# A change to a kernel

A Trainium2 kernel in raw Bass. Each change is traced through the code before it is run; then its result is given, and at the end why.

## The inputs

From the reference program:

~~~python
D_MODEL = 2048
BATCH = 1
SEQ = 512
DEPTH = 1
DEC_BATCH = 8
DEC_SEQ = 8
PAST_LEN = 4096
PAGE_SIZE = 128
H_RET = 4
DK_RET = 128
DV_RET = 256
H_GLA = 4
DK_GLA = 128
DV_GLA = 256
GLA_RANK = 16
GLA_TEMP = 16.0
D_MIX = H_RET * DV_RET + H_GLA * DV_GLA
CHUNK = 64
ROPE_BASE = 10000.0
PEER_HEADS = 8
PEER_NKEYS = 128
PEER_DQ = 256
PEER_TOPK = 16
PEER_BLOCK = 128
N_EXPERTS = PEER_NKEYS * PEER_NKEYS
EPS = 1e-6
IN_SPLITS = (H_RET * DK_RET, H_RET * DK_RET, H_RET * DV_RET, H_RET * DV_RET,
             H_GLA * DK_GLA, H_GLA * DK_GLA, H_GLA * DV_GLA, H_GLA * DV_GLA, GLA_RANK)
D_IN = sum(IN_SPLITS)
IN_CUTS = tuple(int(c) for c in np.cumsum(IN_SPLITS)[:-1])
kernel_name = "hymba_retnet_gla_peer_step"
_drawn_inputs = setup_inputs
def setup_inputs(seed: int = 0) -> dict:
    key = jax.random.key(seed)
    ks = jax.random.split(key, 20)
    n = jax.random.normal
    f32 = jnp.float32
    return {
        "x_prompt": n(ks[0], (BATCH, SEQ, D_MODEL), f32),
        "x_sample": n(ks[1], (DEC_BATCH, DEC_SEQ, D_MODEL), f32),
        "state_ret": 0.5 * n(ks[2], (DEPTH, DEC_BATCH, H_RET, DK_RET, DV_RET), f32),
        "state_gla": 0.5 * n(ks[3], (DEPTH, DEC_BATCH, H_GLA, DK_GLA, DV_GLA), f32),
        "w_norm_mix": 1.0 + 0.01 * n(ks[4], (DEPTH, D_MODEL), f32),
        "w_in": n(ks[5], (DEPTH, D_MODEL, D_IN), f32) * D_MODEL ** -0.5,
        "w_gla_a2": n(ks[6], (DEPTH, GLA_RANK, H_GLA * DK_GLA), f32) * GLA_RANK ** -0.5,
        "b_gla_a": 0.1 * n(ks[7], (DEPTH, H_GLA * DK_GLA), f32),
        "gn_ret_w": 1.0 + 0.01 * n(ks[8], (DEPTH, H_RET, DV_RET), f32),
        "gn_ret_b": 0.01 * n(ks[9], (DEPTH, H_RET, DV_RET), f32),
        "gn_gla_w": 1.0 + 0.01 * n(ks[10], (DEPTH, H_GLA, DV_GLA), f32),
        "w_out": n(ks[11], (DEPTH, D_MIX, D_MODEL), f32) * D_MIX ** -0.5,
        "w_norm_ffn": 1.0 + 0.01 * n(ks[12], (DEPTH, D_MODEL), f32),
        "w_pq": n(ks[13], (DEPTH, D_MODEL, PEER_HEADS * PEER_DQ), f32) * D_MODEL ** -0.5,
        "sub_keys1": n(ks[14], (DEPTH, PEER_HEADS, PEER_NKEYS, PEER_DQ // 2), f32) * (PEER_DQ // 2) ** -0.5,
        "sub_keys2": n(ks[15], (DEPTH, PEER_HEADS, PEER_NKEYS, PEER_DQ // 2), f32) * (PEER_DQ // 2) ** -0.5,
        "u_tab": n(ks[16], (DEPTH, N_EXPERTS, D_MODEL), f32) * D_MODEL ** -0.5,
        "v_tab": 0.5 * n(ks[17], (DEPTH, N_EXPERTS, D_MODEL), f32),
        "w_norm_final": 1.0 + 0.01 * n(ks[18], (D_MODEL,), f32),
    }
def setup_inputs(seed=0):
    import zlib
    import numpy as np
    out = dict(_drawn_inputs(seed))
    spreads = {}
    factors = {'gn_ret_w': 131.441,
     'gn_ret_b': 123.162,
     'gn_gla_w': 130.406,
     'w_norm_final': 182.834,
     'w_norm_ffn': 34.981}
    for name, (base, spread) in spreads.items():
        noise = np.random.default_rng([zlib.crc32(name.encode()), seed]).standard_normal(out[name].shape)
        drawn = base * np.exp(spread * noise) if base else spread * noise
        out[name] = __import__('jax').numpy.asarray(drawn.astype(out[name].dtype))
    for name, factor in factors.items():
        out[name] = (out[name] * factor).astype(out[name].dtype)
    return out
~~~

## The kernel

This version passes the check below. Parts that the changes do not touch are left out, as marked.

~~~python
from contextlib import ExitStack
import numpy as np
import concourse.bass as bass
from concourse import mybir
F32 = mybir.dt.float32
F32R = mybir.dt.float32r
U32 = mybir.dt.uint32
ALU = mybir.AluOpType
ACT = mybir.ActivationFunctionType
AX = mybir.AxisListType
P = 128
D = 2048
KT = D // P
SEQ, NSEQ, LSEQ = 512, 8, 8
NSMP = NSEQ * LSEQ
TILES = SEQ // P + 1
PTILES = TILES - 1
TP = TILES * P
PAST = 4096
EPS = 1e-6
H, DK, DV = 4, 128, 256
RANK, TEMP = 16, 16.0
PROJ = 2 * (2 * H * DK + 2 * H * DV)
NB = 512
KQ = 4
QR, KR, VR, GR, QG, KG, VG, GG = 0, 512, 1024, 2048, 3072, 3584, 4096, 5120
SUB, BLK = 8, 32
LOG_A_MIN = -20.0
EXP_MAX = 80.0
HEADS, NKEYS, TOPK, DQ = 8, 128, 16, 128
HK = HEADS * TOPK
DENSE0 = P
ND = PTILES * P - P + NSMP
GT = 32
NG = ND // GT
CH = 4
NCH = NKEYS // CH
DS = D // 512
UB = 8
ROUTE_B = TILES
GATE_B = NG // 2
GATHER_B = NKEYS // UB - ROUTE_B - GATE_B
GAMMA = [1.0 - 2.0 ** (-5 - h) for h in range(H)]
def wait(eng, sem, value):
    if not (isinstance(value, int) and value <= 0):
        eng.wait_ge(sem, value)
class Steps:
    def __init__(self, eng, sem):
        self.eng, self.sem, self.base, self.n, self.offset = eng, sem, 0, 0, 0
    def __call__(self, ins):
        self.n += 1
        ins.then_inc(self.sem, 1)
    def wait(self):
# ... lines 54 to 59 stand in the diff
    return ap.unsqueeze(axis).broadcast_to(shape)
class Alloc:
    def __init__(self, nc, ctx, name):
        self.nc, self.ctx, self.name, self.sems = nc, ctx, name, []
        ctx.callback(self.clear)
    def clear(self):
        for sem in self.sems:
            self.nc.gpsimd.sem_clear(sem)
        self.nc.all_engine_barrier()
    def sb(self, name, shape, dt=F32):
        return self.ctx.enter_context(self.nc.sbuf_tensor(f"{self.name}_{name}", shape, dt))
    def ps(self, name, shape):
        return self.ctx.enter_context(self.nc.psum_tensor(f"{self.name}_{name}", shape, F32))
    def sem(self, name):
        self.sems.append(self.ctx.enter_context(self.nc.semaphore(f"{self.name}_{name}")))
        return self.sems[-1]
    def gpsimd_dma_sem(self, name):
        return self.nc.alloc_semaphore(f"{self.name}_{name}")
def newton_rsqrt(nc, dve, out, mean, root, tmp):
    dve(nc.vector.reciprocal(out, root))
    dve.wait()
    dve(nc.vector.tensor_tensor(tmp, out, out, ALU.mult))
    dve.wait()
    dve(nc.vector.tensor_tensor(tmp, tmp, mean, ALU.mult))
    dve.wait()
    dve(nc.vector.tensor_scalar(tmp, tmp, -0.5, 1.5, ALU.mult, ALU.add))
    dve.wait()
    dve(nc.vector.tensor_tensor(out, out, tmp, ALU.mult))
    dve.wait()
class Weights:
    def __init__(self, nc, ctx, name, dram, small=None):
        self.dram = dram
        self.raw = [ctx.enter_context(nc.sbuf_tensor(f"{name}_raw{s}", [P, KT // KQ, NB], F32)) for s in range(KQ)]
        self.raw_in = [ctx.enter_context(nc.semaphore(f"{name}_raw_in{s}")) for s in range(KQ)]
        self.sems, self.small = list(self.raw_in), None
        if small is not None:
            self.small_dram = small
            self.small = ctx.enter_context(nc.sbuf_tensor(f"{name}_small", [P, KT * P], F32))
            self.small_in = ctx.enter_context(nc.semaphore(f"{name}_small_in"))
            self.sems.append(self.small_in)
    def load_first(self, sp):
        if self.small is not None:
            sp.dma_start(self.small[:], self.small_dram.rearrange("p k n -> p (k n)")).then_inc(self.small_in, 16)
        for q in range(KQ):
            sp.dma_start(self.raw[q][:], self.dram[0, q]).then_inc(self.raw_in[q], 16)
def norm_transpose(nc, name, hi, lo, ident_dram, src, ahead, norm=None, row=None):
    with ExitStack() as ctx:
        a = Alloc(nc, ctx, name)
        X = a.sb("x", [P, TILES, D])
        ident = a.sb("ident", [P, P])
        if norm is not None:
            weight, junk = a.sb("weight", [P, D]), a.sb("junk", [P, D])
            xn = [a.sb(f"xn{s}", [P, D]) for s in range(2)]
            ss, mean, root, rstd, tmp = (a.sb(s, [P, TILES]) for s in ("ss", "mean", "root", "rstd", "tmp"))
        bank = [a.ps(f"t{b}", [P, 4, P]) for b in range(8)]
        x_in = [a.sem(f"x_in{t}") for t in range(TILES)]
        ident_in, weight_in, squared, meaned, rooted, normed = (
            a.sem(s) for s in ("ident_in", "weight_in", "squared", "meaned", "rooted", "normed"))
        turned, hi_done, lo_done, stored, dstep = (a.sem(s) for s in ("turned", "hi_done", "lo_done", "stored", "dstep"))
        block = ctx.enter_context(nc.Block())
# ... lines 120 to 126 stand in the diff
                sp.dma_start(row, xn[0][:]).then_inc(stored, 16)
                sp.wait_ge(stored, 16)
        @block.scalar
        def _(act):
            act.dma_start(ident[:], ident_dram).then_inc(ident_in, 16)
            if norm is not None:
                act.dma_start(weight[:], norm.partition_broadcast(P)).then_inc(weight_in, 16)
# ... lines 134 to 146 stand in the diff
                if t > 0:
                    split_hi(t - 1)
            split_hi(TILES - 1)
        @block.vector
# ... lines 151 to 174 stand in the diff
                    scale(t)
                if t > 0:
                    split_lo(t - 1)
            split_lo(TILES - 1)
        @block.tensor
        def _(pe):
            pe.wait_ge(ident_in, 16)
            for t in range(TILES):
                if norm is not None:
# ... lines 184 to 198 stand in the diff
        a.sems.extend(weights.sems)
# ... lines 200 to 216 stand in the diff
        block = ctx.enter_context(nc.Block())
        @block.sync
        def _(sp):
            def load(blk, q):
                sp.wait_ge(lo_done, KQ * (blk - 1) + q + 1)
                sp.dma_start(raw[q][:], weights.dram[blk, q]).then_inc(raw_in[q], 16)
            with sp.Fori(1, blocks) as blk:
                for q in range(KQ):
# ... lines 225 to 232 stand in the diff
                act.wait_ge(raw_in[q], 16 * (blk + 1))
                if q < KQ - 1:
                    wait(act, unit_done, (KQ - 1) * (blk - 1) + q + 1)
                else:
# ... lines 237 to 251 stand in the diff
                for t in range(TILES):
                    load_residual(0, t)
            if small is not None:
                act.wait_ge(weights.small_in, 16)
                nc.scalar.copy(sparts[0], weights.small[:]).then_inc(small_hi, 1)
            for q in range(KQ - 1):
                split_hi(0, q)
            if small is not None:
# ... lines 260 to 268 stand in the diff
            with act.Fori(1, blocks - 1) as blk:
                for q in range(1, KQ):
                    split_hi(blk, q)
                split_hi(blk + 1, 0)
                evacuate(blk)
            for q in range(1, KQ):
                split_hi(blocks - 1, q)
            evacuate(blocks - 1)
            for t in range(TILES):
                act.wait_ge(stored[t], 16 * blocks)
            if small is not None:
                act.wait_ge(small_stored, 16)
        @block.vector
        def _(vec):
# ... lines 283 to 325 stand in the diff
                    pe.wait_ge(lo_done, KQ * blk + q + 1)
                    for t in range(TILES):
                        if q == 0:
                            wait(pe, staged, TILES * (blk - 1) + t + 1)
                        tok = slice(t * P, (t + 1) * P)
                        for k in range(ks):
# ... lines 332 to 337 stand in the diff
                            last.then_inc(bank_done, 1)
                    if q < KQ - 1:
                        last.then_inc(unit_done, 1)
            products(0)
            with pe.Fori(1, blocks) as blk:
                products(blk)
def mixer(nc, name, c, proj, alr_dram, w_a2, gn, states, new_states, mix):
    W = 4 * P
    with ExitStack() as ctx:
        a = Alloc(nc, ctx, name)
        qk_r = a.sb("qk_r", [P, 8, DK])
        v_r = a.sb("v_r", [P, H, DV])
        g_r = a.sb("g_r", [P, H * DV])
        qk_g = a.sb("qk_g", [P, 8, DK])
        v_g = a.sb("v_g", [P, H, DV])
        g_g = a.sb("g_g", [P, H * DV])
        parts = [(qk_r, QR), (v_r, VR), (g_r, GR), (qk_g, QG), (v_g, VG), (g_g, GG)]
        ident = a.sb("ident", [P, P])
        rope = a.sb("rope", [P, TILES, 2, DK // 2])
        mask_r = a.sb("mask_r", [P, H, P])
        mask_rs = a.sb("mask_rs", [NSMP, H, NSMP])
        qdec = a.sb("qdec", [P, H, P])
        qdec_s = a.sb("qdec_s", [P, H, NSMP])
        kdec = a.sb("kdec", [P, H])
        kdec_s = a.sb("kdec_s", [NSMP, H])
        causal = a.sb("causal", [P, P])
        causal_s = a.sb("causal_s", [NSMP, NSMP])
        keep = a.sb("keep", [P, W])
        keep_s = a.sb("keep_s", [P, H * NSMP])
        seq_cols = a.sb("seq_cols", [P, NSEQ, NSMP])
# ... lines 368 to 374 stand in the diff
                  (seq_cols, c["seq_cols"]), (seq_rows, c["seq_rows"]), (wa2, w_a2)]
        rot = a.sb("rot", [P, 8, DK])
        ra = a.sb("ra", [P, 8, DK // 2])
        rb = a.sb("rb", [P, 8, DK // 2])
        kd = a.sb("kd", [P, H, DK])
        qT = a.sb("qT", [P, H, P])
        kT = a.sb("kT", [P, H, P])
        qdT = a.sb("qdT", [P, H, P])
        at_r = a.sb("at_r", [P, H, P])
        at_g = a.sb("at_g", [P, H, P])
        at_gs = a.sb("at_gs", [NSMP, H, NSMP])
        S_r = a.sb("S_r", [P, H, DV])
        S_g = a.sb("S_g", [P, H, DV])
        stats = a.sb("stats", [P, H, 6])
        mv = a.sb("mv", [P, H, 2])
        var = a.sb("var", [P, H])
        root = a.sb("root", [P, H])
        rstd = a.sb("rstd", [P, H])
        tmp = a.sb("tmp", [P, H])
# ... lines 394 to 410 left out
        part_in = [a.sem(f"part_in{n}") for n in range(6)]
        const_in, alr_in, ones_set, zeros_set = (a.sem(s) for s in ("const_in", "alr_in", "ones_set", "zeros_set"))
        (rotated, k_decayed, r_turned, r_copied, q_decayed, r_scored, r_masked, r_out, r_states, r_stepped,
         r_var, r_root, r_silu, r_mixed) = (a.sem(s) for s in (
             "rotated", "k_decayed", "r_turned", "r_copied", "q_decayed", "r_scored", "r_masked", "r_out", "r_states",
             "r_stepped", "r_var", "r_root", "r_silu", "r_mixed"))
        (z_made, z_log, args_made, decays_made, g_turned, g_weighted, g_scored, g_masked, g_out, kl_turned, kl_copied,
         g_states, g_stepped, g_squared, g_var, g_root, g_silu, g_mixed) = (a.sem(s) for s in (
# ... lines 419 to 423 left out
        q_masked, k_masked, seq_states, seq_stepped = (a.sem(s) for s in ("q_masked", "k_masked", "seq_states", "seq_stepped"))
        final_out, dstep, astep = a.sem("final_out"), a.sem("dstep"), a.sem("astep")
        block = ctx.enter_context(nc.Block())
        def rows(t):
            return P if not (isinstance(t, int) and t == PTILES) else NSMP
        def seg(t, kind):
# ... lines 430 to 433 left out
            at = 0
# ... lines 435 to 443 left out
        def _(sp):
            for tile_, src in consts:
                sp.dma_start(tile_[:], src).then_inc(const_in, 16)
# ... lines 447 to 449 left out
            sp.dma_start(alr[0:RANK, :], alr_dram).then_inc(alr_in, 16)
            def load(t, n, used, count):
# ... lines 452 to 456 left out
                sp.dma_start(flat[0:R, :], proj[bass.ds(t * P, R), col:col + 1024]).then_inc(part_in[n], 16)
# ... lines 458 to 468 left out
            for n in range(2):
                S = (S_r, S_g)[n]
                sp.wait_ge((r_stepped, g_stepped)[n], PTILES)
# ... lines 472 to 474 left out
        def _(pool):
# ... lines 476 to 479 left out
            def store_mix(t, group):
                pool.wait_ge((r_mixed, g_mixed)[group], t + 1)
                pool.dma_start(mix[bass.ds(t * P, P), group * 1024:(group + 1) * 1024], out[:, group, :]).then_inc(
# ... lines 483 to 501 left out
        def _(act):
            step = Steps(act, astep)
            act.wait_ge(const_in, 16 * n_consts)
            def tile(t):
                R = rows(t)
                step.at(5 * t)
                cols = slice(0, R)
# ... lines 509 to 532 left out
                for h in range(H):
                    ins = nc.scalar.activation(z_abs[0:R, 0:DV], op[h // 2][0:R, h % 2, :], ACT.Square,
                                               accum_out=mv[0:R, h, 0:1])
# ... lines 536 to 549 left out
        def _(vec):
# ... lines 551 to 591 left out
            def tile(t):
# ... lines 593 to 595 left out
                cols = slice(0, R)
# ... lines 597 to 635 left out
                D = seg(t, "D").rearrange("p (b s j) -> p b s j", s=4, j=BLK)
# ... lines 637 to 640 left out
                if not smp:
# ... lines 642 to 648 left out
                    last = bcast(c3[:, :, R - 1], 2, R)
# ... lines 650 to 693 left out
                qs, ks = tr[0][:, :, cols], tr[1][:, :, cols]
# ... lines 695 to 713 left out
                dst, msk = (at_gs, causal_s) if smp else (at_g, causal)
# ... lines 715 to 751 left out
        def _(pe):
# ... lines 753 to 756 left out
            def tile(t):
# ... lines 758 to 800 left out
                D = seg(t, "D").rearrange("p (h g s j) -> p h g s j", h=H, s=4, j=BLK)
# ... lines 802 to 882 left out
class Units:
    def __init__(self, nc, a, per):
        self.nc, self.per = nc, per
        self.raw = [a.sb(f"raw{s}", [P, KT, P]) for s in range(2)]
        self.hi = [a.sb(f"whi{s}", [P, KT, P], F32R) for s in range(2)]
        self.lo = [a.sb(f"wlo{s}", [P, KT, P], F32R) for s in range(2)]
        self.raw_in = [a.sem(f"raw_in{s}") for s in range(2)]
        self.hi_done, self.lo_done, self.done = a.sem("hi_done"), a.sem("lo_done"), a.sem("unit_done")
    def load(self, eng, n, s, table, at):
        wait(eng, self.lo_done, n - 1)
        eng.dma_start(self.raw[s][:].rearrange("p a b -> p (a b)"),
                      table[bass.ds(at, 1)].rearrange("a p x -> (a p) x")).then_inc(self.raw_in[s], 16)
    def split_hi(self, act, n, s):
        act.wait_ge(self.raw_in[s], filled(n, s))
        wait(act, self.done, self.per * (n - 1))
        self.nc.scalar.copy(self.hi[s][:], self.raw[s][:]).then_inc(self.hi_done, 1)
    def split_lo(self, vec, n, s):
        vec.wait_ge(self.hi_done, n + 1)
        self.nc.vector.tensor_tensor(self.lo[s][:], self.raw[s][:], self.hi[s][:].bitcast(F32),
                                     ALU.subtract).then_inc(self.lo_done, 1)
    def ready(self, pe, n):
        pe.wait_ge(self.lo_done, n + 1)
# ... lines 905 to 911 left out
class Hidden(Units):
    def __init__(self, nc, a, table, H, dst, base, count):
        super().__init__(nc, a, 1)
        self.table, self.H, self.dst, self.base, self.count = table, H, dst, base, count
        self.bank = [a.ps(f"hp{b}", [P, 512]) for b in range(2)]
        self.act_out = [a.sb(f"hid{s}", [P, ND]) for s in range(2)]
        self.gelus = a.sem("gelus")
        self.stored = [a.sem(f"hid_stored{s}") for s in range(2)]
    def last(self, i, j):
        return isinstance(i, int) and UB * i + j >= UB * self.count
    def on_sync(self, sp, beside=lambda i, j: None):
        self.load(sp, 0, 0, self.table, self.base)
        self.load(sp, 1, 1, self.table, self.base + 1)
        def body(i):
            for j in range(UB):
# ... lines 927 to 931 left out
                sp.dma_start(self.dst[bass.ds(n + self.base, 1)].rearrange("a p t -> (a p) t"),
                             self.act_out[s][:]).then_inc(self.stored[s], 16)
        turns(sp, body, self.count)
        for s in range(2):
            sp.wait_ge(self.stored[s], 16 * UB // 2 * self.count)
    def on_scalar(self, act, beside=lambda i, j: None):
        self.split_hi(act, 0, 0)
        def body(i):
            for j in range(UB):
# ... lines 941 to 943 left out
                act.wait_ge(self.done, n + 1)
                wait(act, self.stored[s], 8 * (n - s))
                self.nc.scalar.activation(self.act_out[s][:], self.bank[s][:, 0:ND], ACT.Gelu).then_inc(self.gelus, 1)
                beside(i, j)
        turns(act, body, self.count)
    def on_vector(self, vec, beside=lambda i, j: None):
# ... lines 950 to 956 left out
    def on_tensor(self, pe, beside=lambda i, j: None):
        hi, lo = self.H
        mm = self.nc.tensor.matmul
        def body(i):
            for j in range(UB):
# ... lines 962 to 969 left out
                ins.then_inc(self.done, 1)
                beside(i, j)
        turns(pe, body, self.count)
def route(nc, name, c, u_units, H, h_src, hidden, queries, keys, expert_ids, gates0, firsts, seconds, gates):
    HS, C2 = 2 * HEADS, TOPK * TOPK
    with ExitStack() as ctx:
# ... lines 976 to 978 left out
        ident = a.sb("ident", [P, P])
# ... lines 980 to 988 left out
        half = [a.sb(f"half{n}", [P, HEADS, TOPK], U32) for n in range(2)]
# ... lines 990 to 992 left out
        picked = [a.sb(f"picked{n}", [P, HK]) for n in range(2)]
        gate = a.sb("gate", [P, HEADS, TOPK])
        total = a.sb("total", [P, HEADS])
        eid = a.sb("eid", [P, HK])
        tq = [a.ps(f"tq{b}", [P, 4, P]) for b in range(2)]
        sp_ = [a.ps(f"sp{b}", [P, 4, P]) for b in range(2)]
        tg = a.ps("tg", [P, 3, P])
        h_in, q_in, const_in, turned, q_copied, scored, s_copied, found, exps_in, exps = (
            a.sem(x) for x in ("h_in", "q_in", "const_in", "turned", "q_copied", "scored", "s_copied", "found", "exps_in", "exps"))
        chosen, back, kept, dstep, carried = (a.sem(x) for x in ("chosen", "back", "kept", "dstep", "carried"))
        block = ctx.enter_context(nc.Block())
        @block.sync
        def _(sp):
            sp.dma_start(ident[:], c["ident"]).then_inc(const_in, 16)
            sp.dma_start(kt[:], keys).then_inc(const_in, 16)
# ... lines 1008 to 1014 stand in the diff
            def beside(t, j):
                if j == 0 and not hid.last(t, UB):
                    load_q(t + 1)
            hid.on_sync(sp, beside)
        @block.tensor
        def _(pe):
            pe.wait_ge(const_in, 48)
            def turn(t, b):
                if b == 0:
                    pe.wait_ge(q_in, 16 * (t + 1))
                wait(pe, q_copied, 4 * t + b - 1)
                for n in range(4):
                    ins = nc.tensor.transpose(tq[b % 2][:, n, :], q[:, (4 * b + n) * DQ:(4 * b + n + 1) * DQ], ident[:])
                ins.then_inc(turned, 1)
# ... lines 1029 to 1054 left out
        def _(act):
            def copy_q(t, b):
                act.wait_ge(turned, 4 * t + b + 1)
                wait(act, scored, 4 * t)
                nc.scalar.copy(qT[:, 4 * b:4 * b + 4, :], tq[b % 2][:]).then_inc(q_copied, 1)
            def copy_s(t, b):
                act.wait_ge(scored, 4 * t + b + 1)
                wait(act, found, t)
                nc.scalar.copy(s[0][:, 4 * b:4 * b + 4, :], sp_[b % 2][:]).then_inc(s_copied, 1)
            def keep(t):
                act.wait_ge(back, t + 1)
                for n, x in enumerate((firsts, seconds, gates)):
                    nc.scalar.copy(x[:, bass.ds(t * P, P)], tg[:, n, :]).then_inc(kept, 1)
# ... lines 1068 to 1207 left out
def gate_matrix(nc, name, c, u_units, H, hidden, u_rows, h_rows, h_rows_src, expert_ids, dots, firsts, seconds, gates, G):
    B = 4
    per_slot = 2 * GT // UB
    with ExitStack() as ctx:
# ... lines 1212 to 1218 left out
        stage = [a.sb(f"stage{n}", [P, NKEYS, GT]) for n in range(2)]
        dot = a.sb("dot", [P, UB])
        acc = [a.ps(f"acc{n}", [P, B, P]) for n in range(per_slot // B)]
        const_in, cols, seconds_col, seconds_hot, firsts_hot, made, staged, kept, carried = (
            a.sem(x) for x in ("const_in", "cols", "seconds_col", "seconds_hot", "firsts_hot", "made", "staged", "kept",
                               "carried"))
        stored = [a.sem(f"stored{n}") for n in range(2)]
# ... lines 1226 to 1261 left out
        def _(vec):
            vec.wait_ge(const_in, 32)
            def beside(i, j):
                if j == 0:
                    wait(vec, firsts_hot, 2 * GT * i)
                    at = bass.ds(2 * GT * i + DENSE0, 2 * GT)
# ... lines 1268 to 1302 left out
def gather_hidden(nc, name, u_units, H, hidden, u_rows, h_rows, expert_ids, dots, gates0):
    done = UB * GATE_B
# ... lines 1305 to 1342 left out
def outputs(nc, name, v_units, hidden, G, v_rows, expert_ids, dots, acc, accg):
    mult = ALU.mult
    with ExitStack() as ctx:
# ... lines 1346 to 1365 left out
        def _(sp):
            def load_w(i, s):
                wait(sp, w_lo_done, 2 * (i - 1) + s + 1)
                at = bass.ds(CH * (2 * i + s), CH)
                sp.dma_start(W[s][:], hidden[at].rearrange("a p t -> p a t")).then_inc(w_in[s], 16)
                sp.dma_start(Gc[s][:].rearrange("p g a t -> p g (a t)"),
                             G[:, :, at, :].rearrange("g p a t -> p g (a t)")).then_inc(w_in[s], 16)
# ... lines 1373 to 1393 left out
        def _(act):
            def weights_hi(i, s):
                act.wait_ge(gated, 2 * i + s + 1)
                wait(act, un.done, 4 * DS * (2 * i + s - 1))
                nc.scalar.copy(W_hi[s][:], W[s][:]).then_inc(w_hi_done, 1)
# ... lines 1399 to 1409 left out
        def _(vec):
# ... lines 1411 to 1422 left out
            def add(i, s, j, b):
                k = 4 * unit(i, s, j) + b
                vec.wait_ge(un.done, k + 1)
                wait(vec, added, k + 1 - 4 * DS)
                o = acc[:, 4 * j + b, :]
                v.tensor_tensor(o, o, vp[j % 2][b][:, 0:ND], ALU.add).then_inc(added, 1)
            def gathered(i, j):
                r = gat.wait_row(vec, i, j)
                wait(vec, gat.row_used, gat.per * i + j)
                v.scalar_tensor_tensor(accg[:], r[:], w8[:, j:j + 1], accg[:], mult, ALU.add).then_inc(gat.row_used, 1)
            def body(i):
                wait(vec, gat.row_used, gat.per * i)
                v.tensor_scalar(w8[:], dots[:, bass.ds(gat.per * i, gat.per)], 1.0, None, mult).then_inc(w_set, 1)
# ... lines 1436 to 1450 left out
            v.memset(acc[:], 0.0).then_inc(cleared, 1)
# ... lines 1452 to 1458 left out
        def _(pe):
            mm = nc.tensor.matmul
            def body(i):
                for s in range(2):
                    for j in range(DS):
# ... lines 1464 to 1468 left out
                        for b in range(4):
                            wait(pe, added, 4 * (n - 2) + b + 1)
                            o = vp[x][b][:, 0:ND]
                            for e in range(CH):
                                hi, lo = un.hi[x][:, 4 * e + b, :], un.lo[x][:, 4 * e + b, :]
                                mm(o, hi, W_hi[s][:, e, :], start=e == 0, stop=False)
                                mm(o, hi, W_lo[s][:, e, :], start=False, stop=False)
                                ins = mm(o, lo, W_hi[s][:, e, :], start=False, stop=e == CH - 1)
                            ins.then_inc(un.done, 1)
            turns(pe, body, T)
def finish(nc, name, c, sums, w_row, acc, accg, y):
    with ExitStack() as ctx:
        a = Alloc(nc, ctx, name)
        X = [a.sb(f"x{t}", [P, D]) for t in range(TILES)]
        W = a.sb("w", [P, D])
        junk = a.sb("junk", [P, D])
        ident = a.sb("ident", [P, P])
        mean, root, rstd, tmp, ss = (a.sb(n, [P, TILES]) for n in ("mean", "root", "rstd", "tmp", "ss"))
        bank = [a.ps(f"t{b}", [P, 4, P]) for b in range(4)]
        loaded = [a.sem(f"loaded{t}") for t in range(TILES)]
        const_in, turned, summed, squared, meaned, rooted, scaled, done, stored, dstep, half_added = (
            a.sem(s) for s in ("const_in", "turned", "summed", "squared", "meaned", "rooted", "scaled", "done", "stored",
                               "dstep", "half_added"))
        block = ctx.enter_context(nc.Block())
        def rows(t):
            return P if t < PTILES else NSMP
        @block.sync
        def _(sp):
# ... lines 1497 to 1503 stand in the diff
            sp.wait_ge(stored, 16 * TILES)
        @block.tensor
        def _(pe):
            pe.wait_ge(const_in, 32)
            for t in range(1, TILES):
                R = rows(t)
                for b in range(4):
                    wait(pe, half_added, 4 * (t - 2) + b + 1)
                    for k in range(4):
                        ins = nc.tensor.transpose(bank[b][0:R, k, :], acc[:, 4 * b + k, (t - 1) * P:(t - 1) * P + R], ident[:])
                    ins.then_inc(turned, 1)
        @block.scalar
        def _(act):
            for t in range(TILES):
                R = rows(t)
                if t == 0:
                    act.wait_ge(summed, 1)
                else:
                    act.wait_ge(half_added, 4 * t)
                wait(act, squared, t)
                nc.scalar.activation(junk[0:R, :], X[t][0:R, :], ACT.Square, accum_out=ss[0:R, t:t + 1]).then_inc(squared, 1)
                act.wait_ge(meaned, t + 1)
                nc.scalar.activation(root[0:R, t:t + 1], mean[0:R, t:t + 1], ACT.Sqrt).then_inc(rooted, 1)
        @block.vector
        def _(vec):
            v, d = nc.vector, Steps(vec, dstep)
            vec.wait_ge(const_in, 32)
            def add(t):
                R = rows(t)
                vec.wait_ge(loaded[t], 16)
                if t == 0:
                    v.tensor_tensor(X[0][:], X[0][:], accg[:], ALU.add).then_inc(summed, 1)
                    return
                for b in range(4):
                    vec.wait_ge(turned, 4 * (t - 1) + b + 1)
                    x = X[t][0:R, 512 * b:512 * (b + 1)].rearrange("p (k f) -> p k f", k=4)
                    v.tensor_tensor(x, x, bank[b][0:R], ALU.add).then_inc(half_added, 1)
            def norm(t):
                R, at = rows(t), slice(t, t + 1)
                vec.wait_ge(squared, t + 1)
                v.tensor_scalar(mean[0:R, at], ss[0:R, at], 1.0 / D, EPS, ALU.mult, ALU.add).then_inc(meaned, 1)
                vec.wait_ge(meaned, t + 1)
                vec.wait_ge(rooted, t + 1)
                newton_rsqrt(nc, d, rstd[0:R, at], mean[0:R, at], root[0:R, at], tmp[0:R, at])
                v.scalar_tensor_tensor(X[t][0:R, :], X[t][0:R, :], rstd[0:R, at], W[0:R, :], ALU.mult,
                                       ALU.mult).then_inc(done, 1)
            add(0)
            for t in range(1, TILES):
                add(t)
                norm(t - 1)
            norm(TILES - 1)
# ... lines 1555 to 1568 stand in the diff
        norm_transpose(nc, "norm1", hi, lo, ident, x, weights, norm=w["norm_mix"])
        stream_matmul(nc, "in_proj", hi, lo, weights, proj, small=alr)
    mixer(nc, "mixer", consts, proj, alr, w["a2"], w["gn"], states, outs["states"], mix)
    with ExitStack() as ctx:
        hi, lo = parts(ctx, 2)
        weights = Weights(nc, ctx, "w_out", w["out"])
        norm_transpose(nc, "turn_mix", hi, lo, ident, mix, weights)
        stream_matmul(nc, "out_proj", hi, lo, weights, sums, residual=x)
    with ExitStack() as ctx:
        hi, lo = parts(ctx, 3)
        weights = Weights(nc, ctx, "w_pq", w["pq"])
        norm_transpose(nc, "norm2", hi, lo, ident, sums, weights, norm=w["norm_ffn"], row=h_rows)
        stream_matmul(nc, "queries", hi, lo, weights, queries, spill=(h_hi, h_lo))
    with ExitStack() as ctx:
        def sb(name, shape, dt=F32, on=ctx):
            return on.enter_context(nc.sbuf_tensor(name, shape, dt))
        expert_ids, gates0, dots = sb("expert_ids", [P, HK], U32), sb("gates0", [P, HK]), sb("dots", [P, HK])
        with ExitStack() as inner:
            H = [sb(f"dense_{p}", [P, KT, ND], F32R, inner) for p in ("hi", "lo")]
            choices = [sb(n, [P, TP], on=inner) for n in ("firsts", "seconds", "gates")]
            dense = slice(DENSE0, DENSE0 + ND)
            route(nc, "route", consts, tables["u_units"], H, (h_hi[:, :, dense], h_lo[:, :, dense]), hidden, queries, keys,
                  expert_ids, gates0, *choices)
            rows0 = sb("rows0", [P, D], on=inner)
# ... lines 1593 to 1595 left out
        acc, accg = sb("acc", [P, KT, ND]), sb("accg", [P, D])
        outputs(nc, "outputs", tables["v_units"], hidden, G, tables["v_rows"], expert_ids, dots, acc, accg)
        finish(nc, "finish", consts, sums, w["norm_final"], acc, accg, outs["y"])
def kernel(**inputs):
# ... lines 1600 to 1608 left out
        return nc.dram_tensor(name, shape, F32, kind="ExternalOutput").ap()
    def blocks(m):
# ... lines 1611 to 1614 left out
    alr = np.zeros((D, P), np.float32)
# ... lines 1616 to 1649 left out
~~~

## The check

Each version is built for the chip and then run in the instruction-level simulator with its race detector on. The run must end, and the outputs must be finite and agree with the reference within bounds. A version can fail by a data race, a semaphore race, a deadlock, NaN or inf, wrong values, a read of memory that it has not written, or a refusal by the build. The simulator fills memory that was never written with NaN and refuses most reads of bytes that still belong to an earlier tile. The race detector takes semaphore waits and drains, with what follows from them, as order. Queue order serves between TensorE's matmuls and transposes, except in the row-tile case below; on another engine it does not order a compute instruction's write after an earlier compute instruction's read, whatever the distance. It also counts as data races, when nothing orders them, two engines on one PSUM bank and 32-partition quadrant, reads included; two matmuls from different row tiles of one tiling mode into one bank and quadrant; and two Pool instructions in which different Q7 cores both read or both write the same 16 partitions, the cores being counted from each operand's start partition. A wait on an engine's compute instruction covers its earlier compute instructions. Most reads of SBUF or PSUM bytes last written under another tensor's name are refused, padding included.

## Change 1, to the kernel above

~~~diff
--- before.py
+++ after.py
@@ -54,6 +54,8 @@
         self.eng.wait_ge(self.sem, self.base + self.n)
     def at(self, base):
         self.base, self.n = base + self.offset, 0
+def tile_rows(t):
+    return P if t < PTILES else NSMP
 def bcast(ap, axis, count):
     shape = list(ap.shape)
     shape.insert(axis, count)
@@ -120,7 +122,8 @@
         @block.sync
         def _(sp):
             for t in range(TILES):
-                sp.dma_start(X[:, t, :], src[t * P:(t + 1) * P, :]).then_inc(x_in[t], 16)
+                R = tile_rows(t)
+                sp.dma_start(X[0:R, t, :], src[t * P:t * P + R, :]).then_inc(x_in[t], 16)
             ahead.load_first(sp)
             if row is not None:
                 sp.wait_ge(normed, 1)
@@ -134,13 +137,16 @@
             def root_of_mean(t):
                 act.wait_ge(x_in[t], 16)
                 wait(act, squared, t)
-                nc.scalar.activation(junk[:], X[:, t, :], ACT.Square, accum_out=ss[:, t:t + 1]).then_inc(squared, 1)
+                R, at = tile_rows(t), slice(t, t + 1)
+                nc.scalar.activation(junk[0:R, :], X[0:R, t, :], ACT.Square, accum_out=ss[0:R, at]).then_inc(squared, 1)
                 act.wait_ge(meaned, t + 1)
-                nc.scalar.activation(root[:, t:t + 1], mean[:, t:t + 1], ACT.Sqrt).then_inc(rooted, 1)
+                nc.scalar.activation(root[0:R, at], mean[0:R, at], ACT.Sqrt).then_inc(rooted, 1)
             def split_hi(t):
+                R = tile_rows(t)
                 for b in range(4):
                     act.wait_ge(turned, 4 * t + b + 1)
-                    nc.scalar.copy(hi[:, 4 * b:4 * b + 4, t * P:(t + 1) * P], bank[4 * (t % 2) + b][:]).then_inc(hi_done, 1)
+                    nc.scalar.copy(hi[:, 4 * b:4 * b + 4, t * P:t * P + R],
+                                   bank[4 * (t % 2) + b][:, :, 0:R]).then_inc(hi_done, 1)
             for t in range(TILES):
                 if norm is not None:
                     root_of_mean(t)
@@ -151,24 +157,26 @@
         def _(vec):
             dve = Steps(vec, dstep)
             def scale(t):
-                at = slice(t, t + 1)
+                R, at = tile_rows(t), slice(t, t + 1)
                 vec.wait_ge(squared, t + 1)
-                nc.vector.tensor_scalar(mean[:, at], ss[:, at], 1.0 / D, EPS, ALU.mult, ALU.add).then_inc(meaned, 1)
+                nc.vector.tensor_scalar(mean[0:R, at], ss[0:R, at], 1.0 / D, EPS, ALU.mult, ALU.add).then_inc(meaned, 1)
                 vec.wait_ge(meaned, t + 1)
                 vec.wait_ge(rooted, t + 1)
-                newton_rsqrt(nc, dve, rstd[:, at], mean[:, at], root[:, at], tmp[:, at])
+                newton_rsqrt(nc, dve, rstd[0:R, at], mean[0:R, at], root[0:R, at], tmp[0:R, at])
                 wait(vec, turned, 4 * (t - 1))
                 if t == 0:
                     vec.wait_ge(weight_in, 16)
                 if t == 2 and row is not None:
                     vec.wait_ge(stored, 16)
-                nc.vector.scalar_tensor_tensor(xn[t % 2][:], X[:, t, :], rstd[:, at], weight[:], ALU.mult,
+                nc.vector.scalar_tensor_tensor(xn[t % 2][0:R, :], X[0:R, t, :], rstd[0:R, at], weight[0:R, :], ALU.mult,
                                                ALU.mult).then_inc(normed, 1)
             def split_lo(t):
                 for b in range(4):
                     vec.wait_ge(hi_done, 4 * t + b + 1)
-                    part = hi[:, 4 * b:4 * b + 4, t * P:(t + 1) * P]
-                    nc.vector.tensor_tensor(lo[:, 4 * b:4 * b + 4, t * P:(t + 1) * P], bank[4 * (t % 2) + b][:],
+                    R, k4 = tile_rows(t), slice(4 * b, 4 * b + 4)
+                    part = hi[:, k4, t * P:t * P + R]
+                    low = lo[:, k4, t * P:t * P + R] if t < PTILES else hi[:, k4, SEQ + NSMP:TP]
+                    nc.vector.tensor_tensor(low, bank[4 * (t % 2) + b][:, :, 0:R],
                                             part.bitcast(F32), ALU.subtract).then_inc(lo_done, 1)
             for t in range(TILES):
                 if norm is not None:
@@ -184,15 +192,16 @@
                     pe.wait_ge(normed, t + 1)
                 else:
                     pe.wait_ge(x_in[t], 16)
-                rows = xn[t % 2][:] if norm is not None else X[:, t, :]
+                R = tile_rows(t)
+                rows = xn[t % 2][0:R, :] if norm is not None else X[0:R, t, :]
                 for b in range(4):
                     wait(pe, lo_done, 4 * (t - 2) + b + 1)
                     for k in range(4):
-                        last = nc.tensor.transpose(bank[4 * (t % 2) + b][:, k, :], rows[:, (4 * b + k) * P:(4 * b + k + 1) * P],
-                                                   ident[:])
+                        last = nc.tensor.transpose(bank[4 * (t % 2) + b][:, k, 0:R], rows[:, (4 * b + k) * P:(4 * b + k + 1) * P],
+                                                   ident[0:R, 0:R])
                     last.then_inc(turned, 1)
 def stream_matmul(nc, name, hi, lo, weights, dst, small=None, residual=None, spill=None):
-    blocks, ks, halves, ht = weights.dram.shape[0], KT // KQ, 2, TP // 2
+    blocks, ks = weights.dram.shape[0], KT // KQ
     raw, raw_in = weights.raw, weights.raw_in
     with ExitStack() as ctx:
         a = Alloc(nc, ctx, name)
@@ -200,17 +209,20 @@
         whi = [a.sb(f"whi{s}", [P, ks, NB], F32R) for s in range(KQ)]
         wlo = [a.sb(f"wlo{s}", [P, ks, NB], F32R) for s in range(KQ)]
         stage = [a.sb(f"stage{t}", [P, NB]) for t in range(TILES)]
+        low_half = a.sb("low_half", [NSMP, NB])
         acc = [a.ps(f"acc{t}", [P, NB]) for t in range(TILES)]
         stored = [a.sem(f"stored{t}") for t in range(TILES)]
-        hi_done, lo_done, unit_done, bank_done, staged = (
-            a.sem(s) for s in ("hi_done", "lo_done", "unit_done", "bank_done", "staged"))
+        hi_done, lo_done, unit_done, bank_done, staged, low_copied = (
+            a.sem(s) for s in ("hi_done", "lo_done", "unit_done", "bank_done", "staged", "low_copied"))
         if small is not None:
-            half = [a.ps(f"half{s}", [P, ht]) for s in range(halves)]
-            sstage = a.sb("sstage", [RANK, TP])
-            small_hi, small_lo, small_done, small_staged, small_stored = (
-                a.sem(f"small_{s}") for s in ("hi", "lo", "done", "staged", "stored"))
+            half = [a.ps("half0", [P, SEQ]), a.ps("half1", [P, P])]
+            sstage = a.sb("sstage", [RANK, SEQ + NSMP])
+            slow = a.sb("slow", [RANK, NSMP])
+            small_hi, small_lo, small_done, small_copied, small_summed, small_stored = (
+                a.sem(f"small_{s}") for s in ("hi", "lo", "done", "copied", "summed", "stored"))
             sparts = [x[KQ - 1][:].rearrange("p a b -> p (a b)") for x in (whi, wlo)]
         if residual is not None:
+            rstep = a.sem("rstep")
             resid = [a.sb(f"resid{t}", [P, NB]) for t in range(TILES)]
             resid_in = [a.sem(f"resid_in{t}") for t in range(TILES)]
         spilled = a.sem("spilled") if spill is not None else None
@@ -225,8 +237,9 @@
                     load(blk, q)
             if spill is not None:
                 sp.dma_start(spill[0], hi[:].bitcast(F32)).then_inc(spilled, 16)
-                sp.dma_start(spill[1], lo[:].bitcast(F32)).then_inc(spilled, 16)
-                sp.wait_ge(spilled, 32)
+                sp.dma_start(spill[1][:, :, 0:SEQ], lo[:].bitcast(F32)).then_inc(spilled, 16)
+                sp.dma_start(spill[1][:, :, SEQ:SEQ + NSMP], hi[:, :, SEQ + NSMP:TP].bitcast(F32)).then_inc(spilled, 16)
+                sp.wait_ge(spilled, 48)
         @block.scalar
         def _(act):
             def split_hi(blk, q):
@@ -237,15 +250,21 @@
                     wait(act, bank_done, TILES * blk)
                 nc.scalar.copy(whi[q][:], raw[q][:]).then_inc(hi_done, 1)
             def load_residual(blk, t):
-                act.dma_start(resid[t][:], residual[t * P:(t + 1) * P, bass.ds(blk * NB, NB)]).then_inc(resid_in[t], 16)
+                R = tile_rows(t)
+                act.dma_start(resid[t][0:R, :], residual[t * P:t * P + R, bass.ds(blk * NB, NB)]).then_inc(resid_in[t], 16)
             def evacuate(blk):
                 for t in range(TILES):
-                    if residual is None:
+                    R = tile_rows(t)
+                    if t == PTILES:
+                        act.wait_ge(bank_done, TILES * blk + t + 1)
+                        wait(act, staged, TILES * blk)
+                        nc.scalar.copy(low_half[:], acc[t][NSMP:P, :]).then_inc(low_copied, 1)
+                    elif residual is None:
                         act.wait_ge(bank_done, TILES * blk + t + 1)
                         wait(act, stored[t], 16 * blk)
                         nc.scalar.copy(stage[t][:], acc[t][:]).then_inc(staged, 1)
                     act.wait_ge(staged, TILES * blk + t + 1)
-                    act.dma_start(dst[t * P:(t + 1) * P, bass.ds(blk * NB, NB)], stage[t][:]).then_inc(stored[t], 16)
+                    act.dma_start(dst[t * P:t * P + R, bass.ds(blk * NB, NB)], stage[t][0:R, :]).then_inc(stored[t], 16)
                     if residual is not None and not (isinstance(blk, int) and blk == blocks - 1):
                         load_residual(blk + 1, t)
             if residual is not None:
@@ -260,9 +279,10 @@
                 act.wait_ge(small_done, 1)
             split_hi(0, KQ - 1)
             if small is not None:
-                for s in range(halves):
-                    nc.scalar.copy(sstage[:, s * ht:(s + 1) * ht], half[s][0:RANK, :]).then_inc(small_staged, 1)
-                act.wait_ge(small_staged, halves)
+                nc.scalar.copy(sstage[:, 0:SEQ], half[0][0:RANK, :]).then_inc(small_copied, 1)
+                nc.scalar.copy(slow[:], half[1][0:RANK, NSMP:P]).then_inc(small_copied, 1)
+                act.wait_ge(small_copied, 2)
+                act.wait_ge(small_summed, 1)
                 act.dma_start(small, sstage[:]).then_inc(small_stored, 16)
             split_hi(1, 0)
             evacuate(0)
@@ -283,43 +303,55 @@
             def split_lo(blk, q):
                 vec.wait_ge(hi_done, KQ * blk + q + 1)
                 nc.vector.tensor_tensor(wlo[q][:], raw[q][:], whi[q][:].bitcast(F32), ALU.subtract).then_inc(lo_done, 1)
+            def add_halves(blk):
+                t = PTILES
+                vec.wait_ge(low_copied, blk + 1)
+                wait(vec, stored[t], 16 * blk)
+                nc.vector.tensor_tensor(stage[t][0:NSMP, :], acc[t][0:NSMP, :], low_half[:], ALU.add).then_inc(staged, 1)
             def add_residual(blk):
                 for t in range(TILES):
+                    R = tile_rows(t)
                     vec.wait_ge(bank_done, TILES * blk + t + 1)
                     vec.wait_ge(resid_in[t], 16 * (blk + 1))
                     wait(vec, stored[t], 16 * blk)
-                    nc.vector.tensor_tensor(stage[t][:], acc[t][:], resid[t][:], ALU.add).then_inc(staged, 1)
+                    if t < PTILES:
+                        nc.vector.tensor_tensor(stage[t][:], acc[t][:], resid[t][:], ALU.add).then_inc(staged, 1)
+                        continue
+                    vec.wait_ge(low_copied, blk + 1)
+                    nc.vector.tensor_tensor(low_half[:], low_half[:], resid[t][0:R, :], ALU.add).then_inc(rstep, 1)
+                    vec.wait_ge(rstep, blk + 1)
+                    nc.vector.tensor_tensor(stage[t][0:R, :], acc[t][0:R, :], low_half[:], ALU.add).then_inc(staged, 1)
             if small is not None:
                 vec.wait_ge(small_hi, 1)
                 nc.vector.tensor_tensor(sparts[1], weights.small[:], sparts[0].bitcast(F32), ALU.subtract).then_inc(small_lo, 1)
-            if residual is None:
-                with vec.Fori(0, blocks) as blk:
-                    for q in range(KQ):
-                        split_lo(blk, q)
-            else:
-                for q in range(KQ):
-                    split_lo(0, q)
-                split_lo(1, 0)
-                add_residual(0)
-                with vec.Fori(1, blocks - 1) as blk:
-                    for q in range(1, KQ):
-                        split_lo(blk, q)
-                    split_lo(blk + 1, 0)
-                    add_residual(blk)
+            finish_block = add_halves if residual is None else add_residual
+            for q in range(KQ):
+                if small is not None and q == KQ - 1:
+                    vec.wait_ge(small_copied, 2)
+                    nc.vector.tensor_tensor(sstage[:, SEQ:SEQ + NSMP], half[1][0:RANK, 0:NSMP], slow[:],
+                                            ALU.add).then_inc(small_summed, 1)
+                split_lo(0, q)
+            split_lo(1, 0)
+            finish_block(0)
+            with vec.Fori(1, blocks - 1) as blk:
                 for q in range(1, KQ):
-                    split_lo(blocks - 1, q)
-                add_residual(blocks - 1)
+                    split_lo(blk, q)
+                split_lo(blk + 1, 0)
+                finish_block(blk)
+            for q in range(1, KQ):
+                split_lo(blocks - 1, q)
+            finish_block(blocks - 1)
         @block.tensor
         def _(pe):
             if small is not None:
                 pe.wait_ge(small_lo, 1)
-                for s in range(halves):
-                    tok = slice(s * ht, (s + 1) * ht)
-                    for k in range(KT):
-                        w = [x[:, k * P:(k + 1) * P] for x in sparts]
-                        nc.tensor.matmul(half[s][:], w[0], hi[:, k, tok], start=k == 0, stop=False)
-                        nc.tensor.matmul(half[s][:], w[0], lo[:, k, tok], start=False, stop=False)
-                        last = nc.tensor.matmul(half[s][:], w[1], hi[:, k, tok], start=False, stop=k == KT - 1)
+                for k in range(KT):
+                    w = [x[:, k * P:(k + 1) * P] for x in sparts]
+                    nc.tensor.matmul(half[0][:], w[0], hi[:, k, 0:SEQ], start=k == 0, stop=False)
+                    nc.tensor.matmul(half[0][:], w[0], lo[:, k, :], start=False, stop=False)
+                    nc.tensor.matmul(half[0][:], w[1], hi[:, k, 0:SEQ], start=False, stop=k == KT - 1)
+                    nc.tensor.matmul(half[1][:], w[0], hi[:, k, SEQ:TP], start=k == 0, stop=False)
+                    last = nc.tensor.matmul(half[1][:], w[1], hi[:, k, SEQ:TP], start=False, stop=k == KT - 1)
                 last.then_inc(small_done, 1)
             def products(blk):
                 for q in range(KQ):
@@ -332,6 +364,9 @@
                             kk = q * ks + k
                             first, end = kk == 0, kk == KT - 1
                             nc.tensor.matmul(acc[t][:], hi[:, kk, tok], whi[q][:, k, :], start=first, stop=False)
+                            if t == PTILES:
+                                last = nc.tensor.matmul(acc[t][:], hi[:, kk, tok], wlo[q][:, k, :], start=False, stop=end)
+                                continue
                             nc.tensor.matmul(acc[t][:], hi[:, kk, tok], wlo[q][:, k, :], start=False, stop=False)
                             last = nc.tensor.matmul(acc[t][:], lo[:, kk, tok], whi[q][:, k, :], start=False, stop=end)
                         if q == KQ - 1:
@@ -368,7 +403,7 @@
         seq_rows = a.sb("seq_rows", [NSMP, NSEQ])
         gnb = a.sb("gnb", [P, 3, H * DV])
         wa2 = a.sb("wa2", [RANK + 1, H * DK])
-        alr = a.sb("alr", [RANK + 1, TP])
+        alr = a.sb("alr", [RANK + 1, SEQ + NSMP])
         consts = [(ident, c["ident"]), (rope, c["rope"]), (mask_r, c["mask_r"]), (mask_rs, c["mask_rs"]),
                   (qdec, c["qdec"]), (qdec_s, c["qdec_s"]), (kdec, c["kdec"]), (kdec_s, c["kdec_s"]),
                   (causal, c["causal"]), (causal_s, c["causal_s"]), (keep, c["keep"]), (keep_s, c["keep_s"]),
@@ -1008,7 +1043,8 @@
             sp.dma_start(iota[:], c["iota"][:, 0:TOPK]).then_inc(const_in, 16)
             def load_q(t):
                 wait(sp, turned, 4 * t)
-                sp.dma_start(q[:], queries[bass.ds(t * P, P), :]).then_inc(q_in, 16)
+                R = P if not (isinstance(t, int) and t == PTILES) else NSMP
+                sp.dma_start(q[0:R, :], queries[bass.ds(t * P, R), :]).then_inc(q_in, 16)
             load_q(0)
             for part, src in zip(H, h_src):
                 sp.dma_start(part[:].bitcast(F32), src).then_inc(h_in, 16)
@@ -1497,7 +1533,7 @@
             sp.dma_start(ident[:], c["ident"]).then_inc(const_in, 16)
             sp.dma_start(W[:], w_row.partition_broadcast(P)).then_inc(const_in, 16)
             for t in range(TILES):
-                sp.dma_start(X[t][:], sums[t * P:(t + 1) * P, :]).then_inc(loaded[t], 16)
+                sp.dma_start(X[t][0:rows(t), :], sums[t * P:t * P + rows(t), :]).then_inc(loaded[t], 16)
             for t in range(TILES):
                 sp.wait_ge(done, t + 1)
                 sp.dma_start(y[t * P:t * P + rows(t), :], X[t][0:rows(t), :]).then_inc(stored, 16)
@@ -1555,14 +1591,14 @@
 def build(nc, x, w, consts, keys, tables, states, outs):
     def scratch(name, shape):
         return nc.dram_tensor(name, shape, F32, kind="Internal").ap()
-    proj, alr = scratch("proj", (TP, PROJ)), scratch("alr", (RANK, TP))
+    proj, alr = scratch("proj", (TP, PROJ)), scratch("alr", (RANK, SEQ + NSMP))
     mix, sums = scratch("mix", (TP, D)), scratch("sums", (TP, D))
     queries, h_rows = scratch("queries", (TP, D)), scratch("h_rows", (P, D))
     h_hi, h_lo = scratch("h_hi", (P, KT, TP)), scratch("h_lo", (P, KT, TP))
     hidden, G = scratch("hidden", (NKEYS, P, ND)), scratch("gate_mat", (NG, P, NKEYS, GT))
     ident = consts["ident"]
     def parts(ctx, n):
-        return [ctx.enter_context(nc.sbuf_tensor(f"rows{n}_{p}", [P, KT, TP], F32R)) for p in ("hi", "lo")]
+        return [ctx.enter_context(nc.sbuf_tensor(f"rows{n}_{p}", [P, KT, cols], F32R)) for p, cols in (("hi", TP), ("lo", SEQ))]
     with ExitStack() as ctx:
         hi, lo = parts(ctx, 1)
         weights = Weights(nc, ctx, "w_in", w["in"], small=w["alr"])
~~~

### Trace

1. Inventory, in diff order.
- `tile_rows(t)` gives 128 for t=0..3 and 64 for t=4.
- `norm_transpose` works tile 4 on 64 rows: loads, square, root, scale, transposes and both splits. The low part of tile 4 moves to `hi[:, k4, 576:640]`.
- `stream_matmul` gains `low_half`, `slow`, `rstep`, `low_copied`, `small_copied` and `small_summed`. `half` becomes [P,512] and [P,128], and `sstage` is 576 wide.
- The spill becomes three DMAs (48). `evacuate` stores 64 rows for t=4. The Vector loop is restructured, and the small matmuls and products(t=4) change.
- The mixer's `alr` is 576 wide. `load_q` gets an R, `finish` loads 64 rows, DRAM `alr` is 576 wide and `lo` is [P,KT,512].

2. Is the 64-row transpose legal? For t=4 the input is `xn[0][0:64, 128 cols]`, the identity is [64,64] and the output is `bank[b][:, k, 0:64]`, so K=64, M=128, N=64. It begins at row 0, as the full ones do. `wait(pe, lo_done, 4*2+b+1)` orders the bank reuse. Rows 64..127 of X and xn are not read for t=4. `xn[0]` is stored to `h_rows` after `normed` 1, and the `stored` wait at t=2 protects it. The shapes agree.

3. Packed low part. Scalar writes hi columns 512:576 and increments `hi_done`. Vector waits 4t+b+1, reads them and writes 576:640. The bytes are disjoint, and the shared bank is read by Vector only after Scalar's copy. All 128 columns 512:640 are written for every k.

4. Products for t=4. The stationary operand is hi[512:640]. Output rows 0..63 get hi·whi+hi·wlo, and rows 64..127 get lo·whi+lo·wlo. `continue` skips only the third matmul; `last` is set and `stop=end` sits on the wlo one, so `bank_done` still follows. The sum of the halves is the product, with an extra lo·lo term that only adds precision. `lo[:, kk, tok]` is used only for t≤3, at most column 512.

5. Halves without residual, blk=0. Scalar copies t=0..3, taking `staged` to 4, waits `bank_done` 5, copies acc[4][64:128] to `low_half`, and `low_copied` is 1. Vector waits on that, adds acc[4][0:64], and `staged` is 5. Scalar waits for 5 and stores. For blk=1, Scalar's next increment comes after it saw 5, so two writers of `staged` are never unordered. PE rewrites acc[4] after `staged` 5, which also covers Scalar's read through `low_copied`. On the last block the same holds with 5·blk+5. The add has one PSUM input and one SBUF input.

6. Halves with residual. Vector stages t=0..3, while Scalar stands at bank 4 only after `staged` 5·blk+4. Then `low_copied`, the in-place add with resid[4], `rstep` blk+1, and the final add. Reload of resid[4] follows `staged` 5·blk+5. Scalar's next write of `low_half` follows that too. The two SBUF inputs both start at partition 0.

7. Could the new Vector order deadlock? `split_lo(1,0)` needs `hi_done` 5. Scalar gives it before `evacuate(0)`, needing only `unit_done` 1 and `raw_in[0]` 32, which needs `lo_done` 1. A middle trip blk=2 does splits (2,1..3), then (3,0), then finish 2, on both engines alike. The last has splits 1..3 and a finish. Counts match; no cycle.

8. Small projection. PE's start flags are per group, half0 and half1 in separate banks after five full acc banks. Scalar waits `small_done`, splits (0,3), copies half0 and `slow`, and `small_copied` is 2. Vector has finished splits 0..2, adds, and `small_summed` is 1. Scalar then stores 576 columns. `split_lo(0,3)` overwrites wlo[3] only after `hi_done` 4, itself after `small_done`. Closed.

9. Spill. h_hi is filled whole. h_lo is filled 0:576, and `dense` is 128:576 (ND=448), so all of it is covered.

10. Who reads DRAM rows 576..639 now? `evacuate` stores `dst[t*P:t*P + R]` with R=64, so proj, sums and queries are never written there. `finish` reads 64 rows of sums, and norm2 reads 64. The mixer's load uses `flat[0:R, :]` with its own R, whose defining line is left out, as are the column slices of `alr`. `load_q` remains: `R = P if not (isinstance(t, int) and t == PTILES) else NSMP`. Is t an int when it equals 4?

11. The calls are `load_q(0)` and, in `beside`, `load_q(t + 1)` at j==0 unless `hid.last(t, UB)`. Tile 4 is therefore loaded from turn t=3 of ROUTE_B=5 turns. `turns` is left out, but `last` tests `isinstance(i, int) and UB * i + j >= UB * self.count`. With j=UB it must stop t=4 and needs t=4 to be an int; the isinstance test shows that other turns are loop values. A loop with a peeled first and last trip gives body(0), loop 1..3, body(4). The wait helper's int test for values ≤0 fits the peeled first. At t=3 the argument is a register expression, isinstance is false and R=128.

12. Consequence: `queries[bass.ds(512, 128), :]` is read into q[0:128]. Rows 576..639 of `queries` were never written by any instruction; the scratch is Internal and holds NaN. `transpose(tq, q[:, ...], ident[:])` then reads all 128 partitions. Before the change these rows were stored by the 128-row `evacuate`. Only if turn 3 were also peeled would R be 64, with stale but finite q rows left from tile 3.

13. Space: `lo` loses 8 KiB per partition, and `low_half` and `resid`-side additions stay near 2 KiB. No pressure.

14. Weighing: the matmul packing and its semaphores close. The fault is the prefetch of query tile 4 from inside the register loop, which reads 64 unwritten DRAM rows on every schedule. The forecast is a read of never-written memory, possibly reported as NaN. What remains uncertain is the unseen body of `turns`.

Verdict before the run: it reads memory that it has not written, or goes out of bounds (chance of passing: 27 in 100).

### Result

The version produced NaN or inf.

~~~text
NonfiniteError: queries has 131072 nan elements, 50%
~~~

## Trying a fix

Steps 11 and 12 found this fault. The refused read of `queries` covers 128 x 2048 = 262144 elements. Its 131072 NaN, or 50%, are the 64 rows 576..639, which `evacuate` no longer stores. A copy of finite sample rows supplies them independently of the left-out `turns`.

~~~diff
--- before.py
+++ after.py
@@ -1036,4 +1036,5 @@
             a.sem(x) for x in ("h_in", "q_in", "const_in", "turned", "q_copied", "scored", "s_copied", "found", "exps_in", "exps"))
         chosen, back, kept, dstep, carried = (a.sem(x) for x in ("chosen", "back", "kept", "dstep", "carried"))
+        pad_done = a.sem("pad_done")
         block = ctx.enter_context(nc.Block())
         @block.sync
@@ -1044,6 +1045,7 @@
             def load_q(t):
                 wait(sp, turned, 4 * t)
-                R = P if not (isinstance(t, int) and t == PTILES) else NSMP
-                sp.dma_start(q[0:R, :], queries[bass.ds(t * P, R), :]).then_inc(q_in, 16)
+                sp.dma_start(q[:], queries[bass.ds(t * P, P), :]).then_inc(q_in, 16)
+            sp.dma_start(queries[SEQ + NSMP:TP, :], queries[SEQ:SEQ + NSMP, :]).then_inc(pad_done, 16)
+            sp.wait_ge(pad_done, 16)
             load_q(0)
             for part, src in zip(H, h_src):
~~~

The copy reads written rows 512..575 and fills rows 576..639; SP waits for `pad_done` 16 before any query load, so tile 4 reads 128 finite rows. `dense` ends at column 576, so the duplicate tokens should reach no output. `const_in` and `q_in` counts stay as they were. The new semaphore is cleared with the others. The main risk is a later fault hidden behind this one, since the stages after `queries` have not run. Chance of passing: 85 in 100.

The patched version passed the check.

The pass confirms that the unwritten rows were the fault and that finite rows 576..639 cure it; the patched version was not run on a chip. The restored full-width line issues the same loads as before, since no call had taken the narrow branch, so the copy with its wait is what cures. The patch holds `load_q(0)` until the copy lands, although only tile 4 needs those rows. Widening the store in `evacuate` alone would not do, since rows 64..127 of `stage[4]` are no longer written. That the duplicate tokens reach no output rests in part on left-out lines of `route` and of the stages after it.

## Why change 1 failed

The deciding rule is the check's: memory that was never written is filled with NaN. A test such as `isinstance(t, int)` is settled when the kernel is built, so a loop register takes the full-width branch. Before the change, `evacuate` stored all 128 rows of the last tile, which protected the same load.

On a chip (not run) the rows would hold whatever DRAM held. The printed slice `dense` stops at token 576, so the padding tokens look unused, but whether a NaN in a padding row spreads through the transpose against `ident` is unclear.

The trace in hindsight. The trace reached the cause. Step 11 decided it: "At t=3 the argument is a register expression, isinstance is false and R=128". Step 12 followed it to the unwritten rows, and step 14 allowed for "possibly reported as NaN", which is how it was reported.

Step 11 inferred the body of the left-out `turns`; the 50% of a 128-row read settles that doubt. Step 10 left the mixer's row definition open, and the patched version passes with that code unchanged, as with the other 64-row reads. No second fault showed.

To carry over. When a store is narrowed to the valid rows, every later load that covers the dropped rows has to be narrowed too, or those rows have to be written another way; a size chosen by `isinstance(t, int)` stays at full width when the last tile is prefetched from a turn whose index is a register.
